# A change to a kernel

A Trainium2 kernel in raw Bass. Each change is traced through the code before it is run; then its result is given, and at the end why.

## The inputs

From the reference program:

~~~python
D_MODEL = 1024
BATCH = 1
SEQ = 256
DEPTH = 2
D_FF = 2816
A_HEADS = 8
A_KV_HEADS = 2
A_HEAD_DIM = 64
WINDOW = 128
A_BLOCK = 128
B_HEADS = 4
B_KEY_DIM = 128
B_VAL_DIM = 128
B_CHUNK = 64
C_HEADS = 16
C_Q_RANK = 256
C_KV_RANK = 256
C_NOPE = 64
C_ROPE = 32
C_V = 64
C_QBLOCK = 128
ROPE_THETA = 10000.0
LN_EPS = 1e-5
RMS_EPS = 1e-6
DEEPNORM_ALPHA = (2 * DEPTH) ** 0.25
DEEPNORM_BETA = (8 * DEPTH) ** -0.25
N_EVEN = (DEPTH + 1) // 2
N_ODD = DEPTH // 2
N_SUB = 3
A_Q_W = A_HEADS * A_HEAD_DIM
A_KV_W = A_KV_HEADS * A_HEAD_DIM
B_K_W = B_HEADS * B_KEY_DIM
B_V_W = B_HEADS * B_VAL_DIM
HYB_SPLITS = (A_Q_W, A_KV_W, A_KV_W, B_K_W, B_K_W, B_K_W, B_V_W, B_V_W)
HYB_IN = sum(HYB_SPLITS)
HYB_OUT = A_Q_W + B_V_W
MLA_DOWN = C_Q_RANK + C_KV_RANK + C_ROPE
F32 = jnp.float32
kernel_name = 'hybrid_swa_hgrn2_mla_macaron_deepnorm_adaln'
_drawn_inputs = setup_inputs
def setup_inputs(seed: int = 0) -> dict:
    key = jax.random.key(seed)
    ks = jax.random.split(key, 24)
    nrm = lambda k, shape, s: jax.random.normal(k, shape, F32) * s
    d = D_MODEL
    return {
        'x': nrm(ks[0], (BATCH, SEQ, d), 1.0),
        'c': nrm(ks[1], (BATCH, d), 1.0),
        'positions': jnp.broadcast_to(jnp.arange(SEQ, dtype=jnp.int32), (BATCH, SEQ)),
        'ada_w': nrm(ks[2], (DEPTH, d, N_SUB * 3 * d), 0.1 * d ** -0.5),
        'ada_b': nrm(ks[3], (DEPTH, N_SUB * 3 * d), 0.01),
        'ln_g': 1.0 + nrm(ks[4], (DEPTH, N_SUB, d), 0.01),
        'ln_b': nrm(ks[5], (DEPTH, N_SUB, d), 0.01),
        'ffn_w_gate': nrm(ks[6], (DEPTH, 2, d, D_FF), d ** -0.5),
        'ffn_w_up': nrm(ks[7], (DEPTH, 2, d, D_FF), d ** -0.5),
        'ffn_w_down': nrm(ks[8], (DEPTH, 2, D_FF, d), DEEPNORM_BETA * D_FF ** -0.5),
        'hyb_w_in': nrm(ks[9], (N_EVEN, d, HYB_IN), d ** -0.5),
        'hyb_w_out': nrm(ks[10], (N_EVEN, HYB_OUT, d), DEEPNORM_BETA * HYB_OUT ** -0.5),
        'attn_sink': nrm(ks[11], (N_EVEN, A_HEADS), 0.5),
        'hgrn_lb_logits': nrm(ks[12], (DEPTH + 1, B_K_W), 0.1),
        'hgrn_norm_w': 1.0 + nrm(ks[13], (N_EVEN, B_HEADS, B_VAL_DIM), 0.01),
        'mla_w_down': nrm(ks[14], (N_ODD, d, MLA_DOWN), d ** -0.5),
        'mla_q_norm': 1.0 + nrm(ks[15], (N_ODD, C_Q_RANK), 0.01),
        'mla_kv_norm': 1.0 + nrm(ks[16], (N_ODD, C_KV_RANK), 0.01),
        'mla_w_uq': nrm(ks[17], (N_ODD, C_Q_RANK, C_HEADS * (C_NOPE + C_ROPE)), C_Q_RANK ** -0.5),
        'mla_w_ukv': nrm(ks[18], (N_ODD, C_KV_RANK, C_HEADS * (C_NOPE + C_V)), C_KV_RANK ** -0.5),
        'mla_w_out': nrm(ks[19], (N_ODD, C_HEADS * C_V, d), DEEPNORM_BETA * (C_HEADS * C_V) ** -0.5),
    }
def setup_inputs(seed=0):
    import zlib
    import numpy as np
    out = dict(_drawn_inputs(seed))
    spreads = {}
    factors = {'ada_b': 6.899,
     'attn_sink': 8.0,
     'hgrn_lb_logits': 8.0,
     'hgrn_norm_w': 8.0,
     'mla_q_norm': 8.0,
     'mla_kv_norm': 8.0}
    for name, (base, spread) in spreads.items():
        noise = np.random.default_rng([zlib.crc32(name.encode()), seed]).standard_normal(out[name].shape)
        drawn = base * np.exp(spread * noise) if base else spread * noise
        out[name] = jnp.asarray(drawn.astype(out[name].dtype))
    for name, factor in factors.items():
        out[name] = (out[name] * factor).astype(out[name].dtype)
    return out
~~~

## The kernel

This version passes the check below. Parts that the changes do not touch are left out, as marked.

~~~python
import math
from contextlib import ExitStack
import numpy as np
import concourse.bass as bass
from concourse import mybir
F32 = mybir.dt.float32
F32R = mybir.dt.float32r
I32 = mybir.dt.int32
ALU = mybir.AluOpType
ACT = mybir.ActivationFunctionType
AX = mybir.AxisListType
P = 128
D = 1024
# ... lines 14 to 16 left out
NT = SEQ // P
# ... lines 18 to 31 left out
def build(nc, A, out):
# ... lines 33 to 40 left out
    with ExitStack() as ctx:
        def sb(name, shape, dt=F32):
            return ctx.enter_context(nc.sbuf_tensor(name, shape, dt))
# ... lines 44 to 59 left out
        arena = sb("arena", [P, 11264])
# ... lines 61 to 79 left out
        ln_rows = arena[:, 8192:10240].rearrange("p (v n) -> p v n", v=2)
# ... lines 81 to 115 left out
        q_nat = arena[:, 2048:2816].rearrange("p (t h n) -> p t h n", t=NT, h=4)
        k_nat = arena[:, 4096:4864].rearrange("p (t h n) -> p t h n", t=NT, h=4)
        v_nat = [arena[:, n:n + 512].rearrange("p (t n) -> p t n", t=NT) for n in (0, 512, 0, 3072)]
# ... lines 119 to 126 stand in the diff
        angle = sb("angle", [P, 2, NT, 16])
        rot = sb("rot", [P, 2, NT, 32])
        turns = rot[:, 0, :, :].rearrange("p t n -> p (t n)").rearrange("p (v t n) -> p v t n", v=2, t=NT)
        pos_col = sb("pos_col", [P, NT], I32)
        sink_cols = sb("sink_cols", [P, 8])
        neg_max = sb("neg_max", [P, 2, 2])
        den = sb("den", [P, 4, 2])
        rden = sb("rden", [P, 4, 2])
        ssq = sb("ssq", [P, 8])
        rms = sb("rms", [P, 8])
        gate_dram = nc.dram_tensor("gate_scratch", (6, D), F32, kind="Internal").ap()
        banks = [ctx.enter_context(nc.psum_tensor(f"bank{i}", [P, 512], F32)) for i in range(8)]
# ... lines 139 to 176 left out
        dve_step = sem("dve_step")
# ... lines 178 to 180 left out
        n_tr = sem("n_tr")
# ... lines 182 to 186 left out
        ln_rows_in = sem("ln_rows_in")
        x_ready = sem("x_ready")
# ... lines 189 to 232 left out
        kr_done = sem("kr_done")
        q_rot = sem("q_rot")
# ... lines 235 to 288 left out
        HOUT = 13
        FREES = {("proj", 3): 0, ("kT", 0): 2, ("proj", 6): 4, ("proj", 8): 6, ("A", 0): 8, ("A", 2): 10, ("A", 6): 12}
        def hybrid_plan():
            yield from (("proj", 0), ("proj", 1), ("enter", 1), ("split", 3), ("lb", 0), ("proj", 2),
                        ("split", 4), ("scale", 0), ("split", 5), ("lb", 1), ("proj", 3), ("split", 6), ("kT", 0),
                        ("proj", 4), ("split", 7), ("proj", 5), ("split", 8), ("proj", 6), ("split", 9), ("split", 10),
                        ("proj", 7), ("ln", 0), ("Y", 0), ("Y", 1), ("proj", 8), ("dist", 0), ("Z", 0), ("proj", 9), ("Z", 1))
            yield from (("A", 0), ("M", 0), ("hi", 11), ("ln", 1), ("Y", 2), ("proj", 10), ("Z", 2), ("A", 1), ("O", 0),
                        ("M", 1), ("Y", 3), ("lo", 11), ("Z", 3), ("hi", 12), ("proj", 11), ("A", 2), ("O", 1), ("M", 2),
                        ("Y", 4))
            yield from attention_step(0, 8)
            yield from (("lo", 12), ("A", 3), ("O", 2), ("M", 3), ("Z", 4), ("Y", 5), ("hi", 13), ("proj", 12))
            yield from attention_step(1, 8)
            yield from (("O", 3), ("Z", 5), ("A", 4), ("M", 4), ("Y", 6))
            yield from attention_step(2, 8)
            yield from (("lo", 13), ("A", 5), ("O", 4), ("M", 5), ("Y", 7), ("hi", 14))
            yield from attention_step(3, 8)
# ... lines 306 to 322 stand in the diff
        MOUT = 11
        A0, P0, O0, R0 = 8, 14, 4, 2
        MLA_SCALE = 96 ** -0.5
# ... lines 326 to 334 stand in the diff
                      11: (("owin", (1, 0)),), 12: (("out", (0, 0, 0)),), 13: (("out", (0, 0, 1)),),
                      14: (("out", (1, 0, 0)),), 15: (("out", (1, 0, 1)),), 16: (("out", (2, 0)),)}
            behind = {1: (("hi", 7),), 2: (("lo", 7), ("hi", 8)), 3: (("qkT", (1, 1)), ("lo", 8)), 4: (("hi", 9),),
                      5: (("lo", 9), ("hi", 10)), 6: (("qkT", (2, 1)), ("lo", 10)), 7: (("hi", 11),), 8: (("qkT", (3, 0)), ("lo", 11)),
                      9: (("hi", 12),), 10: (("owin", (0, 0)), ("lo", 12)), 11: (("hi", 13),), 12: (("lo", 13),),
                      13: (("owin", (0, 1)), ("hi", 14)), 14: (("lo", 14),), 15: (("hi", 15),), 16: (("lo", 15),)}
            for n in range(18):
                yield from before.get(n, ())
                for stage, m in attention_step(n, 16):
# ... lines 344 to 349 stand in the diff
        def mla_unit(m):
            if m < 8:
                return m // 4, m % 4 // 2, m % 2
            return 2 + m % 4 // 2, (m - 8) // 4, m % 2
        M_KEYS = {0: 3, 2: 4, 4: 7, 6: 8, 8: 11, 10: 15, 14: 16}
        def mla_piece(stage, m):
            g, t = m
            if g == 0:
                return {"kv": 0, "cq": 1, "uq": 4, "ukv": 5}[stage] + 2 * t
            return {"uq": 4 + 4 * g, "ukv": 6 + 4 * g}[stage] + t
        def mla_bank(stage, m):
# ... lines 361 to 363 left out
            return banks[{"kv": 2 * t, "cq": 2 * t + 1, "uq": 4 + t, "ukv": 2 * t}[stage]]
# ... lines 365 to 376 left out
        def free_by_piece(j):
            for s, (kind, _, _) in enumerate(subs):
                n = j - base[s]
                if kind == "mla" and 0 <= n < MOUT:
                    if n < 3:
                        return mla_piece(("kv", "cq", "cq")[n], (0, 1)) + 1
# ... lines 383 to 389 stand in the diff
            def __init__(self, eng, s):
                self.eng, self.s, self.n = eng, s, 0
            def __call__(self, ins):
                ins.then_inc(self.s, 1)
                self.n += 1
            def wait(self):
                self.eng.wait_ge(self.s, self.n)
# ... lines 397 to 409 left out
        def _(sp):
# ... lines 411 to 495 left out
            sp.wait_ge(x_ready, 2 * last_sub + 1)
            sp.dma_start(out[0, 0:P, :], x[:, 0, :]).then_inc(out_done, 16)
            for half in range(2):
                c = slice(half * 512, half * 512 + 512)
                sp.wait_ge(x_ready, 2 * last_sub + 2 + half)
# ... lines 501 to 503 left out
        def _(pool):
# ... lines 505 to 508 left out
            def gate_load(s):
# ... lines 510 to 512 left out
                pool.dma_start(gate_row[:, :], gate_dram[s:s + 1, :].broadcast_to([P, D])).then_inc(gate_ready, 16)
            step(nc.gpsimd.memset(ident[:, :], 0.0))
            step.wait()
# ... lines 516 to 524 left out
            def ln_tail(s):
                def rows():
# ... lines 527 to 531 left out
                    if s > 0:
                        pool.wait_ge(x_ready, 2 * s)
                    for v, w in enumerate((A["ln_g"], A["ln_b"])):
                        pool.dma_start(ln_rows[:, v, :], w[l, sub:sub + 1, :].broadcast_to([P, D]))\
                            .then_inc(ln_rows_in, 16)
# ... lines 537 to 543 left out
            for s, (kind, _, _) in enumerate(subs):
# ... lines 545 to 550 left out
                if kind == "hyb":
                    pool.wait_ge(y_ready, 2 * s)
                    nc.gpsimd.memset(hA[:, :, 0:256], 0.0).then_inc(hA_zero, 1)
                    pool.wait_ge(x_ready, 2 * s)
# ... lines 555 to 561 left out
                    step.wait()
# ... lines 563 to 567 left out
                    step.wait()
# ... lines 569 to 574 left out
                    for stage, m in hybrid_plan():
                        if stage == "ln":
                            for h in range(4):
                                pool.wait_ge(logf_ready, 4 * m + h + 1)
                                nc.gpsimd.tensor_scalar(f_key[m][:, h, :], f_key[m][:, h, :], lb_nom[:, h:h + 1],
                                                        lb_om[:, h:h + 1], ALU.mult, ALU.add).then_inc(k_ready, 1)
# ... lines 581 to 594 left out
                        elif stage == "S":
# ... lines 596 to 600 left out
                        elif stage == "sq":
                            pool.wait_ge(ms_ready, m + 1)
                            nc.gpsimd.tensor_tensor(rms[:, 4 * m:4 * m + 4], ssq[:, 4 * m:4 * m + 4],
                                                    neg_half[:, 0:1].broadcast_to([P, 4]), ALU.pow).then_inc(rms_ready, 1)
                if kind == "mla":
                    for stage, m in mla_plan():
                        if stage == "rms":
                            t = m
# ... lines 609 to 621 stand in the diff
            def split_hi(j0):
                if j0 >= ALL_SLOTS:
                    return
# ... lines 625 to 633 left out
            def enter(s, t):
                u = 2 * s + t
                act.wait_ge(n_tr, 2 * u + 1)
# ... lines 637 to 640 left out
                for q in range(4):
                    if q in ENTRY_ACT[t]:
                        if q == 3:
                            act.wait_ge(n_tr, 2 * u + 2)
                        for k in (2 * q, 2 * q + 1):
                            mm = nc.scalar.activation(scratch[:, k * P:(k + 1) * P], entry_banks(s, t)[q % 2][:, turned(k)],
                                                      ACT.Identity, bias=mod_B[:, s, k:k + 1], scale=mod_G[:, s, k:k + 1])
# ... lines 648 to 673 left out
            for q in range(4):
# ... lines 675 to 677 left out
                for t in range(NT):
                    area, n = (scratch, scratch2)[t], q // 2 * 2 + t
                    act.wait_ge(n_tr, 2 * t + 1)
                    nc.scalar.activation(area[:, k * P:(k + 1) * P], first_bank(t, k), ACT.Identity,
                                         bias=mod_B[:, 0, k:k + 1], scale=mod_G[:, 0, k:k + 1]).then_inc(act_done, 1)
# ... lines 683 to 692 left out
            for s, (kind, _, _) in enumerate(subs):
# ... lines 694 to 717 left out
                if kind == "mla":
                    for stage, m in mla_plan():
# ... lines 720 to 723 left out
                        elif stage == "rot":
                            act.wait_ge(angle_ready, 1)
                            for v, half, sign in ((0, 0, 1.0), (0, 1, 1.0), (1, 0, -1.0), (1, 1, 1.0)):
                                op = nc.scalar.activation(rot[:, v, :, half * 16:half * 16 + 16], angle[:, v, :, :], ACT.Sin,
                                                          scale=sign)
# ... lines 729 to 747 left out
                        elif stage == "uq":
# ... lines 749 to 754 left out
                            nc.scalar.activation(q_nat[:, t, :, :], mla_bank(stage, m)[:, 0:384].rearrange("p (h n) -> p h n", h=4),
                                                 ACT.Copy, scale=rms[:, 2 * t:2 * t + 1]).then_inc(proj_read, 1)
                        elif stage == "ukv":
# ... lines 758 to 762 left out
                            if (g, t) in ((0, 1), (1, 0)):
                                act.wait_ge(kr_done, g + 1)
                            own = rms[:, 2 * t + 1:2 * t + 2]
                            nc.scalar.activation(k_nat[:, t, :, 0:64], kv[:, :, 0:64], ACT.Copy, scale=own)
                            nc.scalar.activation(v_nat[g][:, t, :].rearrange("p (h n) -> p h n", h=4), kv[:, :, 64:128],
                                                 ACT.Copy, scale=own).then_inc(proj_read, 1)
# ... lines 769 to 796 left out
                if kind == "hyb":
                    for stage, m in hybrid_plan():
# ... lines 799 to 809 left out
                        elif stage == "proj" and m < 13:
# ... lines 811 to 825 left out
                            elif g == 5:
                                op = nc.scalar.activation(qT[:, 2 * t:2 * t + 2, :], pair, ACT.Copy, scale=0.125)
# ... lines 828 to 837 left out
                        elif stage == "ln":
                            if m == 0:
                                act.wait_ge(lb_ready, 1)
                            for h in range(4):
                                act.wait_ge(proj_read, (7, 9)[m] + h // 2)
                                nc.scalar.activation(f_cum[m][:, h, :], f_key[m][:, h, :], ACT.Ln, bias=lb[:, h:h + 1],
                                                     scale=lb_om[:, h:h + 1]).then_inc(logf_ready, 1)
                        elif stage == "Y":
                            d, h = divmod(m, 4)
                            if h == 0:
                                act.wait_ge(end_ready, d + 1)
                                nc.scalar.activation(c_dec[:, d, :], c_end, ACT.Exp)
                                nc.scalar.activation(c_half[:, d, :], c_rest, ACT.Exp, scale=0.5)
                            act.wait_ge(mid_ready, m + 1)
# ... lines 852 to 858 stand in the diff
                            if m >= 2:
                                act.wait_ge(pv_done, m - 1)
                            nc.scalar.activation(win_pT[:, m % 2, :], banks[4][:, :], ACT.Copy).then_inc(pT_ready, 1)
                        elif stage == "V":
# ... lines 863 to 865 left out
                            for a in range(2):
                                h = 2 * p + a
                                op = nc.scalar.activation(o_win[:, t, h * 64:h * 64 + 64],
                                                          banks[1][:, a * 64:a * 64 + 64], ACT.Copy,
                                                          scale=rden[:, m % 4, a:a + 1])
                            op.then_inc(o_att, 1)
                        elif stage == "sq":
                            act.wait_ge(ho_done, 8)
                            nc.scalar.activation(h_sq[:, m, :], banks[6 + m][:, :], ACT.Square).then_inc(sq_ready, 1)
                        elif stage == "hT":
# ... lines 876 to 879 left out
                        elif stage == "owin":
                            act.wait_ge(o_tr, OWIN[m] + 1)
# ... lines 882 to 888 left out
        def _(dve):
            step = Count(dve, dve_step)
# ... lines 891 to 911 left out
            def entry_blocks(s, t):
                u = 2 * s + t
                dve.wait_ge(n_tr, 2 * u + 2)
# ... lines 915 to 957 left out
            def mods_of_first(q):
# ... lines 959 to 969 left out
                nc.vector.tensor_tensor(mod_B[:, 0, j], of_pieces(mod_col, 0, 4 * q, 2, 2),
                                        of_pieces(ada_bias, 0, 4 * q, 2, 2), ALU.add).then_inc(first_mods, 1)
# ... lines 972 to 976 left out
            def mods(s):
# ... lines 978 to 982 left out
                step.wait()
# ... lines 984 to 986 left out
                step.wait()
                nc.vector.tensor_tensor(mod_B[:, s, :], mod_B[:, s, :], mod_sh[:, :], ALU.add).then_inc(mods_ready, 1)
            def gate_cols(s):
# ... lines 990 to 995 left out
                step.wait()
                nc.vector.tensor_scalar(gate_col[:, :], gate_col[:, :], 1.0, w, ALU.add, ALU.mult).then_inc(gate_col_ready, 1)
            def residual(s):
                dve.wait_ge(y_ready, 2 * s + 1)
                dve.wait_ge(gate_ready, 16 * (s + 1))
                if s > 0:
                    dve.wait_ge(x_ready, 2 * s - 1)
# ... lines 1003 to 1006 left out
                for half in range(2):
                    c = slice(half * 512, half * 512 + 512)
                    dve.wait_ge(dve_step, step.n - 1)
# ... lines 1010 to 1018 left out
            def added(s, half):
                c = slice(half * 512, half * 512 + 512)
                if s > 0 and half == 0:
                    dve.wait_ge(x_ready, 2 * s)
                step.wait()
# ... lines 1024 to 1027 left out
            def norm_end():
                step.wait()
                step(nc.vector.bn_aggr(mean_var[:, :], stats[:, :, :]))
                step.wait()
                nc.vector.tensor_scalar(var_eps[:, :], mean_var[:, 1:2], LN_EPS, None, ALU.add).then_inc(var_ready, 1)
# ... lines 1033 to 1037 left out
                for half in range(2):
                    c = slice(half * 512, half * 512 + 512)
                    dve.wait_ge(dve_step, step.n - 1 + half)
                    nc.vector.scalar_tensor_tensor(out=x[:, 1, c], in0=x[:, 1, c], scalar=rstd[:, 0:1], in1=ln_rows[:, 1, c],
                                                   op0=ALU.mult, op1=ALU.add).then_inc(x_ready, 1)
            def norm(s, t):
                u = 2 * s + t
                for half in range(2):
                    c = slice(half * 512, half * 512 + 512)
                    dve.wait_ge(dve_step, step.n - 1)
                    step(nc.vector.bn_stats(stats[:, half, :], x[:, t, c]))
                step.wait()
                step(nc.vector.bn_aggr(mean_var[:, :], stats[:, :, :]))
                step.wait()
                nc.vector.tensor_scalar(var_eps[:, :], mean_var[:, 1:2], LN_EPS, None, ALU.add).then_inc(var_ready, 1)
                if s == last_sub:
                    dve.wait_ge(ln_rows_in, 32 * (last_sub + 1))
# ... lines 1055 to 1057 left out
                    step.wait()
                    nc.vector.scalar_tensor_tensor(out=x[:, t, :], in0=x[:, t, :], scalar=rstd[:, 0:1],
                                                   in1=ln_rows[:, 1, :], op0=ALU.mult, op1=ALU.add)\
                        .then_inc(x_ready, 1)
# ... lines 1062 to 1065 left out
            def scale_shift(s, t):
                dve.wait_ge(ln_rows_in, 32 * s)
                step(nc.vector.tensor_tensor(x[:, t, :], x[:, t, :], ln_rows[:, 0, :], ALU.mult))
                step.wait()
                nc.vector.tensor_tensor(x[:, t, :], x[:, t, :], ln_rows[:, 1, :], ALU.add).then_inc(x_ready, 1)
            def chunks(ap):
                return ap.rearrange("p (c n) -> p c n", c=4)
            def hybrid(s):
                for stage, m in hybrid_plan():
# ... lines 1075 to 1082 left out
                    elif stage == "lb" and m == 0:
                        logits = cols[:, 96:108].rearrange("p (v h) -> p v h", v=3)
                        step(nc.vector.tensor_tensor(lb_t, logits[:, 0, :], logits[:, 1, :], ALU.max))
                        step.wait()
                        step(nc.vector.tensor_tensor(lb_t, lb_t, logits[:, 2, :], ALU.max))
                        step.wait()
# ... lines 1089 to 1091 left out
                    elif stage == "lb":
                        dve.wait_ge(lb_exp, 1)
                        step(nc.vector.tensor_tensor(lb_t, lb_e[:, 0, :], lb_e[:, 1, :], ALU.add))
                        step.wait()
                        step(nc.vector.tensor_tensor(lb_t, lb_t, lb_e[:, 2, :], ALU.add))
                        step.wait()
                        step(nc.vector.reciprocal(lb_t, lb_t))
                        step.wait()
                        step(nc.vector.tensor_tensor(lb, lb_e[:, 0, :], lb_t, ALU.mult))
                        step.wait()
# ... lines 1102 to 1107 left out
                    elif stage == "ln":
# ... lines 1109 to 1117 left out
                        step.wait()
# ... lines 1119 to 1127 left out
                    elif stage == "Z":
# ... lines 1129 to 1137 left out
                        dve.wait_ge(dve_step, step.n - 1)
                        step(nc.vector.tensor_tensor(chunks(k_end), chunks(e_neg[b]), half, ALU.mult))
                        nc.vector.tensor_tensor(e_mid[b], e_mid[b], hq[:, h, :], ALU.mult)
                        dve.wait_ge(dve_step, step.n - 1)
# ... lines 1142 to 1145 left out
                        part, chunk = both
                        nc.vector.tensor_scalar(q_far[b][:, part:part + 64], e_dec[b][:, 64 * chunk:64 * chunk + 64],
                                                dec[:, 1:2], dec[:, 2:3], ALU.mult, ALU.mult)
                        step.wait()
# ... lines 1150 to 1159 left out
                    elif stage == "S":
# ... lines 1161 to 1174 left out
                        step.wait()
# ... lines 1176 to 1182 left out
                    elif stage == "sq":
# ... lines 1184 to 1186 left out
                        step.wait()
                        nc.vector.tensor_scalar(ssq[:, 4 * m:4 * m + 4], ssq[:, 4 * m:4 * m + 4], 1.0 / P, RMS_EPS,
                                                ALU.mult, ALU.add).then_inc(ms_ready, 1)
# ... lines 1190 to 1195 left out
                    elif stage == "hnorm":
                        dve.wait_ge(rms_ready, m + 1)
                        step.wait()
# ... lines 1199 to 1206 left out
                    elif stage == "owin":
                        out_lo(OWIN[m], 0, banks[(5, 2)[m]], m)
            def angles():
# ... lines 1210 to 1212 left out
                step.wait()
# ... lines 1214 to 1217 left out
                step.wait()
                for v in range(2):
                    op = nc.vector.tensor_scalar(turns[:, v, :, :], angle[:, v, :, :], 0.5 / math.pi, (0.25, 0.0)[v],
                                                 ALU.mult, ALU.add)
                step(op)
                step.wait()
                step(nc.vector.tensor_scalar(turns[:, :, :, :], turns[:, :, :, :], 12582912.0, -12582912.0,
                                             ALU.add, ALU.add))
                step.wait()
                for part in TWO_PI:
                    step(nc.vector.scalar_tensor_tensor(out=angle[:, :, :, :], in0=turns[:, :, :, :], scalar=-part,
                                                        in1=angle[:, :, :, :], op0=ALU.mult, op1=ALU.add))
                    step.wait()
                step(nc.vector.tensor_scalar(angle[:, 0, :, :], angle[:, 0, :, :], math.pi / 2, None, ALU.add))
                step.wait()
# ... lines 1233 to 1235 left out
            def mla(s):
                for stage, m in mla_plan():
                    if stage == "enter":
# ... lines 1239 to 1244 stand in the diff
                    elif stage == "rms":
                        t = m
                        dve.wait_ge(proj_read, P0 + mla_piece("cq", (0, t)) + 1)
                        c2 = slice(2 * t, 2 * t + 2)
                        nc.vector.tensor_scalar(ssq[:, c2], ssq[:, c2], 1.0 / 256, RMS_EPS, ALU.mult, ALU.add)\
                            .then_inc(ms_ready, 1)
                    elif stage == "cn":
# ... lines 1252 to 1255 left out
                        for n in range(2):
                            k, tok = 2 * v + n, slice(t * P, (t + 1) * P)
                            op = nc.vector.scalar_tensor_tensor(out=hT_lo[:, k, tok], in0=c_bank(t, v)[:, n * P:(n + 1) * P],
                                                                scalar=norm_col[:, k:k + 1], in1=hT_hi[:, k, tok].bitcast(F32),
                                                                op0=ALU.mult, op1=ALU.subtract)
                        op.then_inc(cT_ready, 1)
                    elif stage == "kr":
                        t = m
                        dve.wait_ge(c_out, 2 * t + 2)
                        dve.wait_ge(rot_ready, 1)
                        if t > 0:
                            dve.wait_ge(q_rot, t)
                        part = c_nat[:, t, 256:288].rearrange("p (o a n) -> p o a n", o=1, a=2)
                        for v, way in ((0, 1), (1, -1)):
                            own = rot[:, v, t:t + 1, :].rearrange("p o (a n) -> p o a n", a=2)
                            step(nc.vector.tensor_tensor(rp[:, v, 0:1, :].rearrange("p o (a n) -> p o a n", a=2),
                                                         part[:, :, ::way, :], own, ALU.mult))
                        step.wait()
                        nc.vector.tensor_tensor(k_nat[:, t, :, 64:96], rp[:, 0, 0:1, :].broadcast_to([P, 4, 32]),
                                                rp[:, 1, 0:1, :].broadcast_to([P, 4, 32]), ALU.add).then_inc(kr_done, 1)
                    elif stage == "uq":
                        g, t = m
                        dve.wait_ge(proj_read, P0 + mla_piece(stage, m) + 1)
                        dve.wait_ge(kr_done, 1 if m == (0, 0) else 2)
                        if 2 * g + t > 0:
                            dve.wait_ge(q_rot, 2 * g + t)
                        part = q_nat[:, t, :, 64:96]
                        step(nc.vector.tensor_tensor(rp[:, 0, :, :], part, rot[:, 0, t:t + 1, :].broadcast_to([P, 4, 32]), ALU.mult))
                        for c, src in ((slice(0, 16), slice(16, 32)), (slice(16, 32), slice(0, 16))):
                            step(nc.vector.tensor_tensor(rp[:, 1, :, c], part[:, :, src],
                                                         rot[:, 1, t:t + 1, c].broadcast_to([P, 4, 16]), ALU.mult))
                        step.wait()
                        nc.vector.tensor_tensor(q_nat[:, t, :, 64:96], rp[:, 0, :, :], rp[:, 1, :, :], ALU.add)\
                            .then_inc(q_rot, 1)
                    elif stage == "qkT":
# ... lines 1291 to 1297 stand in the diff
                    elif stage == "S":
                        b = m % 2
                        dve.wait_ge(s_done, A0 + m + 1)
                        if m >= 2:
# ... lines 1302 to 1313 left out
                    elif stage == "owin":
                        t, half = m
                        out_lo(O0 + 2 * half + t, 4 * half, banks[6 + t], t)
            def out_lo(n, k0, bank, t):
                dve.wait_ge(o_hi, n + 1)
                hi = hT_hi[:, k0:k0 + 4, t * P:(t + 1) * P]
                nc.vector.tensor_tensor(hT_lo[:, k0:k0 + 4, t * P:(t + 1) * P],
                                        bank[:, :].rearrange("p (k n) -> p k n", k=4), hi.bitcast(F32),
# ... lines 1322 to 1324 left out
            for q in range(4):
# ... lines 1326 to 1334 left out
                for t in range(NT):
                    area = (scratch, scratch2)[t]
                    dve.wait_ge(n_tr, 2 * t + 2)
                    nc.vector.tensor_scalar(area[:, (k + 1) * P:(k + 2) * P], first_bank(t, k + 1), mod_G[:, 0, k + 1:k + 2],
                                            mod_B[:, 0, k + 1:k + 2], ALU.mult, ALU.add).then_inc(dve_done, 1)
# ... lines 1340 to 1348 left out
            for s, (kind, _, _) in enumerate(subs):
# ... lines 1350 to 1401 left out
                else:
                    for half in range(2):
                        gated(s, half)
                        added(s, half)
                        step.wait()
# ... lines 1407 to 1409 left out
        def _(pe):
            def enter(s, t):
                if s > 0:
                    pe.wait_ge(n_ready, 2 * (s - 1) + t + 1)
                for bank, ks in zip(entry_banks(s, t), ((0, 1, 4, 5), (2, 3, 6, 7))):
                    for k in ks:
                        mm = nc.tensor.transpose(bank[:, turned(k)], x[:, t, k * P:(k + 1) * P], ident[:, :])
                    mm.then_inc(n_tr, 1)
# ... lines 1418 to 1429 left out
            def out_project(s, i, t, slots, rows, inputs, qs=(0, 1)):
                j0 = base[s] + slots + i
                if qs[0] == 0:
                    if i in inputs:
                        pe.wait_ge(o_ready, inputs[i])
                    if t == 0:
                        slot_wait(j0)
                def part(q, half):
                    k, w = 2 * rows[i] + q, slice(q * D + half * 512, q * D + half * 512 + 512)
                    tok = slice(t * P, (t + 1) * P)
                    return product(out_banks(s, t)[half][:, :], hT_hi[:, k, tok], hT_lo[:, k, tok], w_hi[:, j0 % RING, w],
                                   w_lo[:, j0 % RING, w], i == 0 and q == 0, i == 3 and q == 1)
                if i == 3 and t == 1:
                    for half in range(2):
                        part(0, half)
                        mm = part(1, half)
                        if half == 0:
                            mm.then_inc(y_half, 1)
                else:
                    for q in qs:
                        for half in range(2):
                            mm = part(q, half)
                if qs[-1] == 1:
                    if i == 3:
                        mm.then_inc(y_ready, 1)
                    elif t == 1:
                        mm.then_inc(freed(j0), 1)
            def mla(s):
                for stage, m in mla_plan():
# ... lines 1459 to 1462 left out
                    elif stage in ("kv", "cq"):
# ... lines 1464 to 1466 left out
                        for k in range(KD):
# ... lines 1468 to 1475 left out
                            w, tok = slice(at * width, (at + 1) * width), slice(t * P, (t + 1) * P)
# ... lines 1477 to 1480 left out
                    elif stage in M_SLOT:
# ... lines 1482 to 1495 left out
                        for k in range(2):
                            w, tok = slice(k * width, (k + 1) * width), slice(t * P, (t + 1) * P)
                            mm = product(bank[:, 0:width], hT_hi[:, 2 * v + k, tok], hT_lo[:, 2 * v + k, tok],
                                         w_hi[:, j0 % RING, w], w_lo[:, j0 % RING, w], k == 0, k == 1)
                        mm.then_inc(proj_done, 1)
                    elif stage == "cT":
# ... lines 1502 to 1508 left out
                    elif stage == "qkT":
                        g, t = m
                        pe.wait_ge(q_rot, 2 * g + t + 1)
                        pe.wait_ge(kr_done, 2)
                        pe.wait_ge(proj_read, P0 + mla_piece("ukv", m) + 1)
# ... lines 1514 to 1521 left out
                    elif stage == "S":
                        g, t, p = mla_unit(m)
                        if m in M_KEYS:
                            pe.wait_ge(qk4_ready, M_KEYS[m])
                        if m >= 2:
                            pe.wait_ge(s_exp, A0 + m - 1)
# ... lines 1528 to 1534 stand in the diff
                        pe.wait_ge(s_exp, A0 + m + 1)
                        if m > 0:
                            pe.wait_ge(pT_ready, A0 + m)
# ... lines 1538 to 1543 left out
                    elif stage == "V":
# ... lines 1545 to 1556 left out
                    elif stage == "owin":
# ... lines 1558 to 1563 left out
                        for k in range(4):
                            c = (4 * half + k) * P
                            mm = nc.tensor.transpose(banks[6 + t][:, k * P:(k + 1) * P], m_o[:, t, c:c + P], ident[:, :])
# ... lines 1567 to 1574 left out
            def hybrid(s):
                for stage, m in hybrid_plan():
# ... lines 1577 to 1584 left out
                    elif stage == "proj":
# ... lines 1586 to 1603 left out
                        else:
                            for k in range(KD):
# ... lines 1606 to 1611 left out
                                tok = slice(t * P, (t + 1) * P)
# ... lines 1613 to 1685 left out
                    elif stage == "V":
# ... lines 1687 to 1697 left out
                    elif stage == "hnorm":
# ... lines 1699 to 1703 left out
                    elif stage == "owin":
# ... lines 1705 to 1708 left out
                            pe.wait_ge(s_max, 8)
                        for k in range(4):
                            mm = nc.tensor.transpose(banks[(5, 2)[m]][:, k * P:(k + 1) * P], o_win[:, m, k * P:(k + 1) * P],
# ... lines 1712 to 1721 stand in the diff
                    for k in range(odd, KD, 2):
                        mm = nc.tensor.transpose(first_bank(t, k), x[:, t, k * P:(k + 1) * P], ident[:, :])
                    mm.then_inc(n_tr, 1)
# ... lines 1725 to 1745 left out
            for s, (kind, _, _) in enumerate(subs):
                if kind == "ffn":
                    def up(i, ks=range(KD)):
                        c, t = UNITS[i]
                        for k in ks:
# ... lines 1751 to 1768 left out
                            tok = slice(t * P, (t + 1) * P)
# ... lines 1770 to 1832 left out
def _laid_out(inputs):
# ... lines 1834 to 1840 left out
    def ffn(l, half):
        gate, up, down = (np.asarray(inputs[f"ffn_w_{k}"])[l, half] for k in ("gate", "up", "down"))
        for c in range(0, DFF, CW):
            both = np.concatenate([gate[:, c:c + CW], up[:, c:c + CW]], axis=1)
            yield from (tiles(both[:D // 2]), tiles(both[D // 2:]), tiles(down[c:c + CW]))
# ... lines 1846 to 1848 left out
    def hybrid():
        for c, width in ((512, 256), (2304, 512), (768, 512), (1280, 512), (1792, 512), (0, 512), (2816, 512)):
            yield from columns(np.asarray(inputs["hyb_w_in"])[0], c, width)
        yield from columns(np.asarray(inputs["hyb_w_out"])[0], 0, D)
    def latent():
        down, uq, ukv = (np.asarray(inputs[f"mla_w_{k}"])[0] for k in ("down", "uq", "ukv"))
        yield tiles(down[:, 256:512])
        queries = tiles(np.concatenate([down[:, 0:256], down[:, 512:544]], axis=1))
        yield queries[:, 0:7 * 288]
        yield queries[:, 7 * 288:]
        for g in range(4):
            yield tiles(uq[:, g * 384:g * 384 + 384])
            yield tiles(ukv[:, g * 512:g * 512 + 512])
        yield from columns(np.asarray(inputs["mla_w_out"])[0], 0, D)
# ... lines 1863 to 1866 left out
    w = np.asarray(inputs["ada_w"]).reshape(DEPTH, D, N_SUB * 3, D).transpose(0, 2, 3, 1)
# ... lines 1868 to 1871 left out
    for a in (1, 5, 9, 11, 13, 15):
        ada[0, a] = ada[0, a].reshape(P, KD, P).transpose(2, 1, 0).reshape(P, D)
    return {**inputs, "ada_w": ada, "w": packed, "cols": np.concatenate(rows).T}
def kernel(**inputs):
    import numpy as _np
# ... lines 1877 to 1883 stand in the diff
        a = _np.ascontiguousarray(inputs[name])
        arrays[f"in_{name}_dram"] = a
        aps[name] = nc.dram_tensor(f"in_{name}_dram", a.shape, _mybir.dt.from_np(a.dtype), kind="ExternalInput").ap()
    out = nc.dram_tensor("out_0_dram", (1, SEQ, D), F32, kind="ExternalOutput").ap()
# ... lines 1888 to 1890 left out
~~~

## The check

Each version is built for the chip and then run in the instruction-level simulator with its race detector on. The run must end, and the outputs must be finite and agree with the reference within bounds. A version can fail by a data race, a semaphore race, a deadlock, NaN or inf, wrong values, a read of memory that it has not written, or a refusal by the build. The simulator fills memory that was never written with NaN and refuses most reads of bytes that still belong to an earlier tile.

## Change 1, to the kernel above

~~~diff
--- before.py
+++ after.py
@@ -119,8 +119,8 @@
         mP = arena[:, 1024:2048].rearrange("p (b a n) -> p b a n", b=2, a=2)
         mpT = spare_row.rearrange("p (b n) -> p b n", b=2)
         mqT = arena[0:96, 4864:6912].rearrange("p (b h n) -> p b h n", b=2, h=4)
-        mkT = arena[0:96, 6912:8960].rearrange("p (b h n) -> p b h n", b=2, h=4)
-        m_o = arena[:, 8960:11008].rearrange("p (t n) -> p t n", t=NT)
+        mkT = [arena[0:96, n:n + 1024].rearrange("p (h n) -> p h n", h=4) for n in (6912, 10240)]
+        m_o = sb("m_o", [P, NT, D])
         rp = arena[:, 2816:3072].rearrange("p (m h n) -> p m h n", m=2, h=4)
         norm_col = sb("norm_col", [P, 4])
         freq = sb("freq", [P, 16])
@@ -306,17 +306,12 @@
             yield from (("Z", 6), ("Z", 7), ("proj", 13), ("hg", 0), ("hg", 1), ("A", 6), ("O", 5), ("M", 6))
             yield from attention_step(4, 8)
             yield from (("lo", 14), ("A", 7), ("O", 6), ("M", 7), ("hi", 15))
-            yield from attention_step(5, 8)
-            yield from (("O", 7), ("sq", 0), ("sq", 1), ("owin", 0))
-            yield from attention_step(6, 8)
-            yield from (("lo", 15), ("gate", 0), ("out", (0, 0)), ("hi", 16))
-            yield from attention_step(7, 8)
-            yield from (("hnorm", 0), ("hnorm", 1), ("out", (1, 0)), ("lo", 16), ("hi", 17))
-            yield from attention_step(8, 8)
-            yield from (("hT", 0), ("hT", 1))
-            yield from attention_step(9, 8)
-            yield from (("owin", 1), ("out", (2, 0)), ("lo", 17), ("out", (3, 0)), ("hi", 18), ("lo", 18), ("out", (0, 1)),
-                        ("out", (1, 1)), ("out", (2, 1)), ("next", 0), ("out", (3, 1)))
+            yield from (("S", 5), ("P", 4), ("V", 3), ("E", 5), ("O", 7), ("S", 6), ("owin", 0), ("V", 4), ("P", 5), ("S", 7),
+                        ("sq", 0), ("E", 6), ("sq", 1), ("gate", 0), ("out", (0, 0)), ("E", 7), ("P", 6), ("V", 5), ("hi", 16),
+                        ("out", (1, 0)), ("hnorm", 0), ("hnorm", 1), ("lo", 15), ("hT", 0), ("hT", 1), ("P", 7), ("V", 6),
+                        ("out", (2, 0, 0)), ("lo", 16), ("V", 7), ("out", (2, 0, 1)), ("hi", 17), ("owin", 1), ("lo", 17),
+                        ("out", (3, 0)), ("hi", 18), ("lo", 18), ("out", (0, 1)), ("out", (1, 1)), ("out", (2, 1)), ("next", 0),
+                        ("out", (3, 1)))
         OWIN = (0, 3)
         M_SLOT = {"uq": 3, "ukv": 4}
         M_CQ = 288
@@ -326,9 +321,9 @@
         def mla_plan():
             yield from (("kv", (0, 0)), ("kv_out", 0), ("rot", 0), ("lo", 2), ("cq", (0, 0)), ("enter", 1), ("cq_out", 0),
                         ("split", 3), ("kr", 0), ("rms", 0), ("kv", (0, 1)), ("cT", 0), ("cn", (0, 0)), ("cn", (0, 1)),
-                        ("scale", 0), ("split", 4), ("cq", (0, 1)), ("kv_out", 1), ("scale", 1), ("cq_out", 1), ("uq", (0, 0)),
-                        ("kr", 1), ("cT", 1), ("rms", 1), ("ukv", (0, 0)), ("cn", (1, 0)), ("hi", 5), ("uq", (0, 1)), ("cn", (1, 1)),
-                        ("lo", 5), ("qkT", (0, 0)), ("ukv", (0, 1)), ("hi", 6), ("uq", (1, 0)), ("qkT", (0, 1)), ("lo", 6))
+                        ("split", 4), ("cq", (0, 1)), ("kv_out", 1), ("cq_out", 1), ("kr", 1), ("rms", 1), ("uq", (0, 0)),
+                        ("cT", 1), ("cn", (1, 0)), ("ukv", (0, 0)), ("uq", (0, 1)), ("cn", (1, 1)), ("hi", 5),
+                        ("qkT", (0, 0)), ("lo", 5), ("ukv", (0, 1)), ("hi", 6), ("uq", (1, 0)), ("qkT", (0, 1)), ("lo", 6))
             before = {1: (("uq", (1, 1)),), 2: (("ukv", (1, 0)),), 3: (("qkT", (1, 0)), ("ukv", (1, 1))),
                       4: (("uq", (2, 0)),), 5: (("uq", (2, 1)), ("ukv", (2, 0))), 6: (("qkT", (2, 0)), ("ukv", (2, 1))),
                       7: (("uq", (3, 0)), ("uq", (3, 1))), 8: (("ukv", (3, 0)), ("ukv", (3, 1))),
@@ -344,6 +339,8 @@
                     yield stage, m
                     if (stage, n) == ("S", 9):
                         yield "qkT", (3, 1)
+                if n in (1, 2, 4, 5):
+                    yield "scale", (n // 4, n % 4 // (1 + (n < 4)))
                 yield from behind.get(n, ())
             yield from (("out", (3, 0)), ("split", 16), ("end", 0), ("owin", (1, 1)), ("out", (0, 1)), ("out", (1, 1)),
                         ("next", 0), ("out", (2, 1)), ("out", (3, 1)))
@@ -383,7 +380,7 @@
                     return mla_piece(("uq", "ukv")[(n - 3) % 2], ((n - 3) // 2, 1)) + 1
             return 0
         def attention_step(n, units):
-            for stage, m in (("S", n), ("P", n - 1), ("V", n - 2)):
+            for stage, m in (("S", n), ("E", n), ("P", n - 1), ("V", n - 2)):
                 if 0 <= m < units:
                     yield stage, m
         class Count:
@@ -609,13 +606,6 @@
                             pool.wait_ge(ms_ready, R0 + t + 1)
                             nc.gpsimd.tensor_tensor(rms[:, 2 * t:2 * t + 2], ssq[:, 2 * t:2 * t + 2],
                                                     neg_half[:, 0:1].broadcast_to([P, 2]), ALU.pow).then_inc(rms_ready, 1)
-                        elif stage == "scale":
-                            t = m
-                            pool.wait_ge(ln_rows_in, 32 * s)
-                            pool.wait_ge(n_tr, 2 * (2 * s + t) + 2)
-                            step(nc.gpsimd.tensor_tensor(x[:, t, :], x[:, t, :], ln_rows[:, 0, :], ALU.mult))
-                            step.wait()
-                            nc.gpsimd.tensor_tensor(x[:, t, :], x[:, t, :], ln_rows[:, 1, :], ALU.add).then_inc(x_ready, 1)
                 ln_tail(s)
         @block.scalar
         def _(act):
@@ -852,7 +842,7 @@
                             nc.scalar.activation(e_neg[b], e_mid[b], ACT.Exp, scale=-1.0)
                             nc.scalar.activation(e_dec[b], f_cum[d][:, h, :], ACT.Exp)
                             nc.scalar.activation(e_mid[b], e_mid[b], ACT.Exp).then_inc(hexp_ready, 1)
-                        elif stage == "S":
+                        elif stage == "E":
                             attention_exp(m)
                         elif stage == "P":
                             act.wait_ge(p_tr, m + 1)
@@ -1239,6 +1229,15 @@
                         enter(s, 1)
                     elif stage in ("split", "lo"):
                         split_lo(base[s] + m)
+                    elif stage == "scale":
+                        t, part = m
+                        if part == 0:
+                            dve.wait_ge(ln_rows_in, 32 * s)
+                            step(nc.vector.tensor_tensor(x[:, t, :], x[:, t, :], ln_rows[:, 0, :], ALU.mult))
+                            scaled = step.n
+                        else:
+                            dve.wait_ge(dve_step, scaled)
+                            nc.vector.tensor_tensor(x[:, t, :], x[:, t, :], ln_rows[:, 1, :], ALU.add).then_inc(x_ready, 1)
                     elif stage == "end":
                         residual(s)
                         norm(s, 0)
@@ -1291,7 +1290,7 @@
                         g, t = m
                         dve.wait_ge(qk4_tr, 2 * g + t + 1)
                         tok = slice(t * P, (t + 1) * P)
-                        nc.vector.tensor_copy(mkT[:, g % 2, :, tok], banks[7][0:96, :].rearrange("p (h n) -> p h n", h=4))\
+                        nc.vector.tensor_copy(mkT[g % 2][:, :, tok], banks[7][0:96, :].rearrange("p (h n) -> p h n", h=4))\
                             .then_inc(qk4_ready, 1)
                         nc.vector.tensor_scalar(mqT[:, g % 2, :, tok], banks[6][0:96, :].rearrange("p (h n) -> p h n", h=4),
                                                 MLA_SCALE, None, ALU.mult).then_inc(qk4_ready, 1)
@@ -1528,7 +1527,7 @@
                         for a in range(2):
                             h = 2 * p + a
                             mm = nc.tensor.matmul(banks[2 + m % 2][:, a * SEQ:(a + 1) * SEQ],
-                                                  mqT[:, g % 2, h, t * P:(t + 1) * P], mkT[:, g % 2, h, :],
+                                                  mqT[:, g % 2, h, t * P:(t + 1) * P], mkT[g % 2][:, h, :],
                                                   start=True, stop=True)
                         mm.then_inc(s_done, 1)
                     elif stage == "P":
@@ -1712,10 +1711,10 @@
                                                      ident[:, :])
                         mm.then_inc(o_tr, 1)
                     elif stage == "out":
-                        i, t = m
+                        i, t, *q = m
                         if m == (0, 0):
                             pe.wait_ge(proj_read, 14)
-                        out_project(s, i, t, HOUT, range(4), {0: OWIN[t] + 1, 2: t + 2})
+                        out_project(s, i, t, HOUT, range(4), {0: OWIN[t] + 1, 2: t + 2}, q or (0, 1))
             def enter_first(t):
                 pe.wait_ge(x_in[t], 16)
                 for odd in range(2):
@@ -1877,7 +1876,7 @@
     import concourse.bacc as _bacc
     from concourse import mybir as _mybir
     from concourse.bass_utils import run_bass_kernel_spmd as _run
-    nc = _bacc.Bacc("TRN2", target_bir_lowering=False, num_devices=1)
+    nc = _bacc.Bacc("TRN2", target_bir_lowering=False, num_devices=1, dynamic_dma_scratch_size=8192)
     arrays, aps = {}, {}
     inputs = _laid_out(inputs)
     for name in _INS:
~~~

### Trace

1. The hunks in order, without judgement.
 - Line 119: `mkT` becomes two arena windows, columns 6912 to 7935 and 10240 to 11263. `m_o` leaves the arena for its own tensor.
 - Line 306: the end of `hybrid_plan` is re-ordered, with `E` stages and split `out` tuples.
 - Line 326: the `mla_plan` prologue is re-ordered: `kr 1` and `rms 1` move ahead of `uq (0, 0)`, and `scale` is dropped.
 - Line 344: `scale` tuples are yielded at n = 1, 2, 4, 5.
 - Line 383: `attention_step` also yields `E`.
 - Line 609: Pool loses its `scale` block, with waits on `ln_rows_in` and `n_tr`.
 - Line 852: ACT's hybrid exp is keyed on `E`.
 - Line 1239: DVE gains `scale` in two parts, incrementing `dve_step` and `x_ready`.
 - Lines 1291 and 1528: new `mkT` indexing.
 - Line 1712: `out` passes `q` on to `out_project`.
 - Line 1877: the DMA scratch size is set to 8192.

2. Space. `m_o` is [128, 2, 1024] fp32, which is 8192 bytes per partition. The Trainium skill's SBUF page gives a 16 KiB descriptor scratch, and the new argument names 8192, so the growth is matched if the argument replaces that default. The other allocations are partly left out, so the total cannot be formed. Fewer scratch bytes hold fewer Pool descriptors; the printed Pool DMAs are broadcasts of rows to 128 partitions. Nothing printed shows this ring overflowing.

3. Arena windows. `mqT` ends at 6912, `mkT[0]` covers 6912 to 7936, `ln_rows` 8192 to 10240, and `mkT[1]` 10240 to 11264, which equals the arena width. The old `mkT` reached 8960 and so lay over `ln_rows`; the new one does not. That is what permits a late `scale`. Shapes: 1024 columns as h = 4 by 256, and `[:, :, tok]` gives [96, 4, 128], equal to the bank 7 view. `mkT[g % 2][:, h, :]` is [96, 256], as before. Writers of `m_o` are in left-out lines but use the same name.

4. Does the `scale` arithmetic reach each half once? `(n // 4, n % 4 // (1 + (n < 4)))` gives n=1: (0, 0); n=2: (0, 1); n=4: (1, 0); n=5: (1, 1). Part 0 sets `scaled = step.n` after `Count` raises n, and part 1 waits `dve_step >= scaled`. The name is local to `mla` and assigned before use.

5. Is the removed Pool wait `n_tr >= 2 * (2 * s + t) + 2` missed? DVE runs stage `("enter", 1)` earlier in its own queue, and `entry_blocks` waits `n_tr >= 2 * u + 2` with u = 2s+1 if `enter` calls it with (s, 1). `enter`'s body on DVE is left out. That value covers both t. `ln_rows_in >= 32 * s` is carried over. At the MLA sub, s = 4 if each layer is ffn, mixer, ffn; the two final writes raise `x_ready` to 7 and 8, which `residual` (7) and `added` (8) ask for. Both now come from the engine that makes the other printed increments. No fault is visible here.

6. Hybrid tail. `OWIN = (0, 3)` calls for the order owin 0, hT 0, hT 1, owin 1 in `o_ready`; the new plan has that order. `out (2, 0, 0)` waits `o_ready >= 2`, which follows hT 0. Slots 13 to 16 are needed by i = 0 to 3: `lo 15` precedes `out (2, 0, 0)`, `lo 16` precedes `out (3, 0)`, and `lo 14` precedes `out (1, 0)`. For `(2, 0, 0)` q is `[0]`, so the `o_ready` and slot waits run; for `(2, 0, 1)` q is `[1]` and neither is needed again. With t = 0 and i = 2 no increment is due. V 3 stands before owin 0, and V 7 before owin 1. The bank waits of `S`, `P` and `V` are left out.

7. Order of `E` against `S`: each `E n` follows `S n` in both the explicit list and `attention_step`. PE has no printed `E` branch in the MLA or hybrid code, and ACT's hybrid branch takes `E`. For MLA the corresponding ACT branch is left out; `S` is still yielded, so either key would find its stage.

8. MLA prologue on DVE. The new sequence reads: `cq_out 1`, `kr 1`, `rms 1`, `uq (0, 0)`, `cT 1`, and so on. Before, it was `cq_out 1`, `uq (0, 0)`, `kr 1`. Does `kr` depend on `uq`? Its code, which lies between the hunks at 1239 and 1291 and is unchanged, has:
 `if t > 0: dve.wait_ge(q_rot, t)`
 For t = 1 this asks `q_rot >= 1`.

9. Who raises `q_rot`? The printed increment is in the DVE `uq` stage, at the end of the rotation: `.then_inc(q_rot, 1)`. Could it already be nonzero? PE's `qkT` waits `q_rot >= 2 * g + t + 1` with no offset, and `uq` itself waits `2 * g + t` for a later piece, so the count is one per `uq`, from zero at g = t = 0. N_ODD is 1, so no earlier MLA sub has raised it.

10. Hand run of DVE. `kr 0`: t = 0 has no `q_rot` wait, and `kr_done` becomes 1. `rms 0`, `cn (0, 0)`, `cn (0, 1)` and `split 4` follow. `kr 1`: `c_out >= 4` is met by the output stages before it and `rot_ready >= 1` is met already; then `q_rot >= 1` is asked with `q_rot` = 0. The next increment belongs to `uq (0, 0)`, two stages later in this same DVE stream. The waits are issued in stream order, so DVE never reaches it.

11. Could another engine free it? ACT's `uq` stage raises `proj_read`, not `q_rot`; PE raises `proj_done`. The wait guarded `rp`, which the two stages share: under the old order `kr 1` had to follow `uq (0, 0)`'s last read. The re-order reverses the pair and leaves the wait behind. The mirror wait in `uq (0, 0)` is `kr_done >= 1`, already satisfied, which does not help DVE pass.

12. Weighing. The self-wait in step 10 does not depend on the schedule: it holds on each run at the MLA sub. Unseen bank waits in the hybrid tail could fail earlier, but nothing printed shows them doing so. The forecast is that DVE stops in `kr 1` waiting on an increment that stands behind it in its own stream, PE and ACT then run out of met waits, and the run does not end.

Verdict before the run: it deadlocks (chance of passing: 4 in 100).

### Result

The version deadlocked.

~~~text
DeadlockException: Deadlock detected!
simulate(): machine quiescent with 24 timeline(s) still parked — deadlock:
  core 0 I-2026: parked on SemWait { wait: SyncWait { sync_type: semaphore, id: 191, ant_name: Some("proj_done"), wait_mode: sem_ge_imm, wait_value: Some(21), wait_reg: None }, receive_overhead_ns: 4 }
  core 0 I-4007: parked on SemWait { wait: SyncWait { sync_type: semaphore, id: 227, ant_name: Some("q_rot"), wait_mode: sem_ge_imm, wait_value: Some(1), wait_reg: None }, receive_overhead_ns: 7 }
  core 0 I-690: parked on SemWait { wait: SyncWait { sync_type: semaphore, id: 105, ant_name: Some("lo_ready1"), wait_mode: sem_ge_imm, wait_value: Some(21), wait_reg: None }, receive_overhead_ns: 0 }
  core 0 I-8604: parked on SemWait { wait: SyncWait { sync_type: semaphore, id: 234, ant_name: Some("cT_ready"), wait_mode: sem_ge_imm, wait_value: Some(3), wait_reg: None }, receive_overhead_ns: 29 }
[cut]
~~~

## Trying a fix

Steps 8 to 11 of the trace found it: the wait for `q_rot` at least 1 is DVE's in `kr 1`. A repair must still order the uses of `rp`: `kr 1` after `kr 0`, and now `uq (0, 0)` after `kr 1`, so `kr_done` 1, then 2.

~~~diff
--- before.py
+++ after.py
@@ -1264,5 +1264,5 @@
                         dve.wait_ge(rot_ready, 1)
                         if t > 0:
-                            dve.wait_ge(q_rot, t)
+                            dve.wait_ge(kr_done, t)
                         part = c_nat[:, t, 256:288].rearrange("p (o a n) -> p o a n", o=1, a=2)
                         for v, way in ((0, 1), (1, -1)):
@@ -1276,5 +1276,5 @@
                         g, t = m
                         dve.wait_ge(proj_read, P0 + mla_piece(stage, m) + 1)
-                        dve.wait_ge(kr_done, 1 if m == (0, 0) else 2)
+                        dve.wait_ge(kr_done, 2)
                         if 2 * g + t > 0:
                             dve.wait_ge(q_rot, 2 * g + t)
~~~

`kr 1` now waits on the increment of `kr 0`, which stands ahead of it, and `uq (0, 0)` waits for `kr 1`'s last read of `rp`. Both counts are met in stream order, and `q_rot` keeps its total. The risk is a fault that the stop hid: a left-out wait in the late `scale`, the new `mkT` window or the re-ordered units. The printed counts show none, so a pass is likelier than not. Chance of passing: 85 in 100.

The patched version passed the check.

The pass confirms that the `q_rot` cycle is gone and that the simulator finds no race on `rp`; the patched version was not run on a chip. The patch cures the fault: `kr 1` waits for `kr 0` and `uq (0, 0)` for `kr 1`, order that the shared `rp` needs, and no more. It keeps all of change 1. The other hunks passed together, none tested alone.

## Why change 1 failed

A wait can pass only if its increment comes from another engine that can proceed or stands earlier in the same stream. This follows from the code: one DVE stream issues its waits in order. Before the change `uq (0, 0)` ran first, so the wait in `kr 1` was met and protected `rp`.

The hang guide of the Trainium skill names unsatisfiable semaphore waits as a cause of kernel hangs, so a chip would hang too (not run).

The trace in hindsight. The forecast was right. Steps 8 to 11 decided it, and they hold. The recounts agree: `q_rot` is 0 at `kr 1`, `uq (0, 0)` is two stages on, and the `scale` tuples and `x_ready` 7 and 8 come out as written.

Step 5 leaned on the left-out `enter` body, step 6 on left-out bank waits, step 7 on the left-out MLA branch of ACT, and step 2 on a total that could not be formed. Step 3 is false where it credits the late `scale` to the new `mkT` windows alone: the old `m_o`, columns 8960 to 11008, also lay over `ln_rows`, so its move out of the arena is needed too. The patched version keeps all those edits, so its pass settles them for the simulator only. Step 10's `c_out` and `rot_ready` increments are also left out; the patched version keeps both waits in `kr 1` and passes, so both can be met there. PE's `qkT (0, 0)` asks for the same `q_rot` count, and the message names no engine. If `proj_done` counts pieces as `proj_read` does, the parked wait for 21 is for `uq (0, 1)`, which PE must finish before `qkT (0, 0)`, so the parked `q_rot` wait is DVE's.

To carry over. When stages of one engine's stream are re-ordered, check for each stage whose order against another has changed, whether it waits or increments, that every count waited for is reached by increments that stand earlier in that stream or come from another engine that can proceed. A wait that guarded a shared scratch tile must follow the new order of its users.
